# A change to a kernel

A Trainium2 kernel in raw Bass. Each change is traced through the code before it is run; then its result is given, and at the end why.

## The inputs

From the reference program:

~~~python
D_MODEL = 2048
BATCH = 1
SEQ = 256
DEPTH = 1
MEM_LEN = 256
MEM_HEADS = 4
MEM_HEAD_DIM = D_MODEL // MEM_HEADS
BLOCK_Q = 128
SB_HEADS = 8
SB_HEAD_DIM = D_MODEL // 16
SB_WIDTH = SB_HEADS * SB_HEAD_DIM
DIFF_HEADS = 8
DIFF_V_DIM = D_MODEL // 16
DIFF_QK_DIM = DIFF_V_DIM // 2
DIFF_Q_WIDTH = DIFF_HEADS * 2 * DIFF_QK_DIM
DIFF_WIDTH = DIFF_HEADS * DIFF_V_DIM
MIX_WIDTH = SB_WIDTH + DIFF_WIDTH
IN_SPLITS = (SB_WIDTH, SB_WIDTH, SB_WIDTH, DIFF_Q_WIDTH, DIFF_Q_WIDTH, DIFF_WIDTH)
IN_WIDTH = sum(IN_SPLITS)
ROPE_DIM = DIFF_QK_DIM // 4
ROPE_THETA = 500000.0
PEER_HEADS = 8
N_KEYS = 128
N_EXPERTS = N_KEYS * N_KEYS
PEER_TOPK = 16
PEER_QUERY_DIM = 256
PEER_HALF = PEER_QUERY_DIM // 2
PEER_TOKEN_BLOCK = 128
LN_EPS = 1e-5
RMS_EPS = 1e-6
DEEPNORM_ALPHA = (2 * DEPTH) ** 0.25
DEEPNORM_BETA = (8 * DEPTH) ** -0.25
kernel_name = "hybrid_stickbreak_diffattn_peer_deepnorm"
_drawn_inputs = setup_inputs
def setup_inputs(seed: int = 0) -> dict:
    key = jax.random.key(seed)
    ks = jax.random.split(key, 24)
    f32 = jnp.float32
    beta = DEEPNORM_BETA
    nrm = lambda k, shape: jax.random.normal(k, shape, dtype=f32)
    col_scale = jnp.concatenate([jnp.ones((2 * SB_WIDTH,), f32), beta * jnp.ones((SB_WIDTH,), f32),
                                 jnp.ones((2 * DIFF_Q_WIDTH,), f32), beta * jnp.ones((DIFF_WIDTH,), f32)])
    mkv_scale = jnp.concatenate([jnp.ones((D_MODEL,), f32), beta * jnp.ones((D_MODEL,), f32)])
    return {
        "x": nrm(ks[0], (BATCH, SEQ, D_MODEL)),
        "mem": nrm(ks[1], (BATCH, MEM_LEN, D_MODEL)),
        "w_in": nrm(ks[2], (DEPTH, D_MODEL, IN_WIDTH)) * (D_MODEL ** -0.5) * col_scale,
        "sb_norm_gain": 1.0 + 0.02 * nrm(ks[3], (DEPTH, SB_HEADS, SB_HEAD_DIM)),
        "df_lambda": 0.1 * nrm(ks[4], (DEPTH, 4, DIFF_QK_DIM)),
        "df_subln_gain": 1.0 + 0.02 * nrm(ks[5], (DEPTH, DIFF_V_DIM)),
        "w_o": nrm(ks[6], (DEPTH, MIX_WIDTH, D_MODEL)) * (MIX_WIDTH ** -0.5) * beta,
        "ln1_gain": 1.0 + 0.02 * nrm(ks[7], (DEPTH, D_MODEL)),
        "ln1_bias": 0.02 * nrm(ks[8], (DEPTH, D_MODEL)),
        "w_mq": nrm(ks[9], (DEPTH, D_MODEL, D_MODEL)) * (D_MODEL ** -0.5),
        "w_mkv": nrm(ks[10], (DEPTH, D_MODEL, 2 * D_MODEL)) * (D_MODEL ** -0.5) * mkv_scale,
        "w_mo": nrm(ks[11], (DEPTH, D_MODEL, D_MODEL)) * (D_MODEL ** -0.5) * beta,
        "ln2_gain": 1.0 + 0.02 * nrm(ks[12], (DEPTH, D_MODEL)),
        "ln2_bias": 0.02 * nrm(ks[13], (DEPTH, D_MODEL)),
        "w_pq": nrm(ks[14], (DEPTH, D_MODEL, PEER_HEADS * PEER_QUERY_DIM)) * (D_MODEL ** -0.5),
        "peer_sub_keys": nrm(ks[15], (DEPTH, 2, N_KEYS, PEER_HALF)) * (PEER_HALF ** -0.5),
        "peer_u": nrm(ks[16], (DEPTH, N_EXPERTS, D_MODEL)) * (D_MODEL ** -0.5),
        "peer_v": nrm(ks[17], (DEPTH, N_EXPERTS, D_MODEL)) * beta,
        "ln3_gain": 1.0 + 0.02 * nrm(ks[18], (DEPTH, D_MODEL)),
        "ln3_bias": 0.02 * nrm(ks[19], (DEPTH, D_MODEL)),
    }
def setup_inputs(seed=0):
    import zlib
    import numpy as np
    out = dict(_drawn_inputs(seed))
    spreads = {}
    factors = {'df_lambda': 3.234,
     'ln3_gain': 23.036,
     'ln3_bias': 23.541,
     'df_subln_gain': 2.676,
     'sb_norm_gain': 2.927}
    for name, (base, spread) in spreads.items():
        noise = np.random.default_rng([zlib.crc32(name.encode()), seed]).standard_normal(out[name].shape)
        drawn = base * np.exp(spread * noise) if base else spread * noise
        out[name] = __import__('jax').numpy.asarray(drawn.astype(out[name].dtype))
    for name, factor in factors.items():
        out[name] = (out[name] * factor).astype(out[name].dtype)
    return out
~~~

## The kernel

This version passes the check below. Parts that the changes do not touch are left out, as marked.

~~~python
import math
from contextlib import ExitStack
import concourse.bass as bass
from concourse import mybir
F32 = mybir.dt.float32
F32R = mybir.dt.float32r
U32 = mybir.dt.uint32
ALU = mybir.AluOpType
ACT = mybir.ActivationFunctionType
AX_X = mybir.AxisListType.X
P = 128
BANK = 512
NEG_BIG = -1.0e30
NEG_MAX = -3.0e38
ROPE_THETA = 500000.0
LAMBDA_INIT = 0.8 - 0.6 * math.exp(-0.3 * 0)
LN_EPS, RMS_EPS = 1e-5, 1e-6
ALPHA = 2.0 ** 0.25
class Steps:
    def __init__(self, eng, sem):
        self.eng, self.sem, self.base, self.n = eng, sem, 0, 0
    def did(self, ins):
        ins.then_inc(self.sem, 1)
        self.n += 1
    def wait(self, but=0):
        self.eng.wait_ge(self.sem, self.base + self.n - but)
    def enter(self, i, per):
        self.start, self.per = self.base + self.n, per
        self.base, self.n = self.start + i * per, 0
    def leave(self, times):
        assert self.n == self.per, (self.n, self.per)
        self.base, self.n = self.start + times * self.per, 0
def layer_program(nc, x, mem, w_in, sb_gain, df_lambda, df_gain, w_o, ln1_g, ln1_b, w_mq, w_mkv,
                  w_mo, ln2_g, ln2_b, w_pq, sub_keys, peer_u, peer_v, ln3_g, ln3_b, rope, out):
    D = x.shape[2]
    NT = x.shape[1] // P
    T = NT * P
    KB = D // P
    SK = 2
    NS = KB // SK
    NP = D // BANK
    SBH, DH = sb_gain.shape[1], sb_gain.shape[2]
    SBW = SBH * DH
    QD = df_lambda.shape[2]
    ROT = rope.shape[1] // 2
    PH = w_pq.shape[2] // (2 * P)
    NKEY = sub_keys.shape[2]
    TOPK = 16
    MH = 4
    MB = KB // MH
    SB_SCALE, DF_SCALE, M_SCALE = DH ** -0.5, QD ** -0.5, (D // MH) ** -0.5
    assert (P, T, KB, NP) == (DH, 2 * P, 16, 4) and NKEY == P and PH == SBH == 8
    x_rows = x[0].rearrange("(t p) n -> p t n", p=P)
    mem_rows = mem[0].rearrange("(t p) n -> p t n", p=P)
    out_rows = out[0].rearrange("(t p) n -> p t n", p=P)
    gates_dram = nc.dram_tensor("gates_scratch", (P * P * T,), F32, kind="Internal").ap()
    x2_dram = nc.dram_tensor("x2_scratch", (P, NT * D), F32, kind="Internal").ap()
    gates_by_one = gates_dram.rearrange("(e one) -> e one", one=1)
    gates_by_expert = gates_dram.rearrange("(e t) -> e t", t=T)
    with ExitStack() as ctx:
        def sb(name, cols, dt=F32):
            return ctx.enter_context(nc.sbuf_tensor(name, [P, cols], dt))
        def sem(name):
            return ctx.enter_context(nc.semaphore(name))
        RC = NT * D
        RAW, SPLIT = 8, 4
        SC = SK * BANK
        base = -(-nc.sbuf_base // 32) * 32
        TEMPS = 5632
        arena = sb("arena", 7 * RC + (RAW + 2 * SPLIT) * SC + TEMPS)
        def at(name, col, cols, dt=F32):
            return nc.alloc_sbuf_tensor_at(name, [P, cols], dt, offset=base + 4 * col)
        RING = (RAW + 2 * SPLIT) * SC
        HOME = {0: RING, 2: RING + RC, 4: RING + 2 * RC, 6: RING + 3 * RC, 1: RING + 4 * RC, 3: RING + 5 * RC,
                5: RING + 6 * RC}
        TA = RING + 7 * RC
        r0, r1, r2, r3, r4, r5, r6 = [at(f"region{n}", HOME[n], RC) for n in range(7)]
        p0, p1, p3, p4 = [at(f"parts{n}", HOME[n], RC, F32R) for n in (0, 1, 3, 4)]
        ring = at("weight_ring", 0, RING)
        ta = at("temps", TA, TEMPS)
        ta_parts = at("temp_parts", TA, TEMPS, F32R)
        split_ring = at("split_ring", RAW * SC, 2 * SPLIT * SC, F32R)
        def blocks(r):
            return r[:, :].rearrange("p (k t) -> p k t", k=KB)
        def rows(r):
            return r[:, :].rearrange("p (t n) -> p t n", t=NT)
        def parts(hi, lo):
            return [[r[:, k * T:(k + 1) * T] for k in range(KB)] for r in (hi, lo)]
        def mixed_rest(k):
            kind, b, hh = k // SBH, k % SBH // 2, k % 2
            c = kind * D + hh * SBW + b * T
            return p3[:, c:c + T]
        xT = memT = parts(p0, p4)
        mixedT = [parts(p1, p3)[0], [mixed_rest(k) for k in range(KB)]]
        x1T = coT = x2T = parts(p1, p3)
        mixed_lo = p3[:, :].rearrange("p (m h n) -> p m h n", m=2, h=2)
        cqT = blocks(r0)
        sb_v, df_v = rows(r2)[:, :, 0:SBW], rows(r2)[:, :, SBW:D]
        z1 = rows(r0)
        x1 = rows(r2)
        df_qk = rows(r3)
        gain_b, bias_b = r4[:, 0:D], r4[:, D:2 * D]
        x_in, mkT, x2 = rows(r5), blocks(r5), rows(r5)
        mem_in, mv, key_scores = rows(r6), rows(r6), rows(r6)
        def slots(r, n, first=0):
            return [r[:, (first + s) * SC:(first + s + 1) * SC] for s in range(n)]
        raw, w_hi, w_lo = slots(ring, RAW), slots(split_ring, SPLIT), slots(split_ring, SPLIT, SPLIT)
        UW = KB // 2 * P
        US = 3
        UNITS = 2 * NKEY
        NATIVE = 2 * 3 * NT * PH
        u_raw = [at(f"u_raw{s}", HOME[5] + s * UW, UW) for s in range(US)]
        u_t = [at(f"u_turned{s}", HOME[5] + (US + s) * UW, UW) for s in range(US)]
        u_lo = [at(f"u_lo{s}", HOME[5] + (US + s) * UW, UW, F32R) for s in range(US)]
        u_hi = [at(f"u_hi{s}", HOME[5] + (2 * US + s) * UW, UW, F32R) for s in range(US)]
        xw = r0
        E = at("experts", 0, NKEY * T)
        HALF, QTR = D // 2, D // 4
        v_raw = [r5[:, s * HALF:(s + 1) * HALF] for s in range(4)]
        v_hi, v_lo = [[p3[:, (4 * n + s) * QTR:(4 * n + s + 1) * QTR] for s in range(4)] for n in range(2)]
        e_hi, e_lo = [[ta_parts[:, 4096 + (2 * n + s) * T:4096 + (2 * n + s + 1) * T] for s in range(2)]
                      for n in range(2)]
        g_ring = [ta[:, 5120 + s * T:5120 + (s + 1) * T] for s in range(2)]
        gain3_b, bias3_b = ta[:, 0:D], ta[:, D:2 * D]
        x2_back = rows(r1)
        def by_mixed(a):
            return a.rearrange("p (h k q s) -> p h k q s", h=2, q=4, s=32)
        def mixed_parts(q):
            return [(slice((2 * q + n) * T, (2 * q + n + 1) * T), 2 * (q % 2) + n) for n in range(2)]
        y_out = rows(r0)
        ident = sb("ident", P)
        before = sb("before", P)
        neg_after = sb("neg_after", P)
        neg_ones = sb("neg_ones", P)
        causal = sb("causal", T)
        rope_cs = sb("rope_cs", NT * 2 * ROT)
        sbg = sb("sbg", SBW)
        dfg = sb("dfg", DH)
        keysT = sb("keysT", 2 * NKEY)
        iota = sb("iota", TOPK)
        small = sb("small", 128)
# ... lines 142 to 146 left out
        HR = ROT // 2
        k_st = ta[:, 0:512]
        df_st = ta[:, 512:1536].rearrange("p (t q c) -> p t q c", t=NT, q=2)
        ZC = 3 * P
# ... lines 151 to 184 left out
        ps = ctx.enter_context(nc.psum_tensor("ps", [P, 8, BANK], F32))
        def bank(b, n=1):
            return ps[:, b:b + n, :].rearrange("p b c -> p (b c)")
# ... lines 188 to 200 left out
        s_ready, stick_ready = sem("s_ready"), sem("stick_ready")
        smax_ready, p_ready, wexp_in, wexp_out = sem("smax_ready"), sem("p_ready"), sem("wexp_in"), sem("wexp_out")
        w_ready, pw_ready = sem("w_ready"), sem("pw_ready")
        o_ready, pT_ready, pT_copied = sem("o_ready"), sem("pT_ready"), sem("pT_copied")
        ss_ready, ms_ready, rms_ready, o_normed = sem("ss_ready"), sem("ms_ready"), sem("rms_ready"), sem("o_normed")
        do_ready, oT_ready, oT_hi, oT_copied = sem("do_ready"), sem("oT_ready"), sem("oT_hi"), sem("oT_copied")
        z_landed, gb_landed = sem("z_landed"), sem("gb_landed")
        var_ready, rstd_ready, x_ready = sem("var_ready"), sem("rstd_ready"), sem("x_ready")
        cs_ready, cmax_ready, cp_ready, cn_ready = sem("cs_ready"), sem("cmax_ready"), sem("cp_ready"), sem("cn_ready")
        cT_ready, cT_copied = sem("cT_ready"), sem("cT_copied")
        co_ready, co_hi, co_copied = sem("co_ready"), sem("co_hi"), sem("co_copied")
        keys_landed, keysT_ready, keysT_copied = sem("keys_landed"), sem("keysT_ready"), sem("keysT_copied")
        ks_ready, ks_copied = sem("ks_ready"), sem("ks_copied")
        spilled, x2_landed = sem("spilled"), sem("x2_landed")
        zeros_set, zeroed, g_added = sem("zeros_set"), sem("zeroed"), sem("g_added")
        top_ready, gexp_ready, gate_ready = sem("top_ready"), sem("gexp_ready"), sem("gate_ready")
        u_landed = [sem(f"u_landed{s}") for s in range(US)]
        u_turned, u_hi_ready, u_lo_ready, u_used = sem("u_turned"), sem("u_hi_ready"), sem("u_lo_ready"), sem("u_used")
        gelu_ready = sem("gelu_ready")
        g_landed, e_scaled = [sem(f"g_landed{s}") for s in range(2)], sem("e_scaled")
        v_landed = [sem(f"v_landed{s}") for s in range(4)]
        e_hi_ready, e_lo_ready, v_hi_ready, v_lo_ready = sem("e_hi_ready"), sem("e_lo_ready"), sem("v_hi_ready"), sem("v_lo_ready")
        v_used = sem("v_used")
        waited = sem("waited")
        y_ready, y_stored = sem("y_ready"), sem("y_stored")
        PS = 2 * NS
        IN_PAIRS = w_in.shape[2] // (2 * BANK)
        MKV0 = IN_PAIRS
        WO0 = MKV0 + w_mkv.shape[2] // (2 * BANK)
        MQ0 = WO0 + NP // 2
        MO0 = MQ0 + NP // 2
        PQ0 = MO0 + NP // 2
        BODIES = SBH // 2
        CREDIT = 2
        HELD = 3
        QUERY_LOADS = PQ0 * (PS // RAW)
        block = ctx.enter_context(nc.Block())
        @block.sync
        def _(sp):
            def load_x(qs):
                for q in qs:
                    cols = slice(q * BANK, (q + 1) * BANK)
                    sp.dma_start(x_in[:, :, cols], x_rows[:, :, cols]).then_inc(x_landed[q], 16)
            def load_pair(w, i, pair, first=False):
                for j in range(PS):
                    if not (first and j < RAW):
                        sp.wait_ge(lo_ready, pair * PS + (j + 1 - RAW))
                    cols = w[0][:, bass.ds(i * 2 * BANK + (j // NS) * BANK, BANK)]
                    src = cols.rearrange("(s k p) n -> s p k n", s=NS, p=P)[j % NS]
                    dst = raw[j % RAW].rearrange("p (k n) -> p k n", k=SK)
                    sp.dma_start(dst, src).then_inc(w_landed[j % RAW], 16)
                    if first and j == 1:
                        load_x(range(2, NP))
            load_x(range(2))
# ... lines 255 to 261 left out
            def load_query_weights(pair, js):
                rows_of = w_pq[0].rearrange("(m q k s) n -> m q s k n", m=2, q=4, k=KB // 2)
                for j in js:
                    sp.wait_ge(lo_ready, (PQ0 + pair) * PS + (j + 1 - RAW))
                    m, k = j % NS // 4, SK * (j % 4)
                    cols = slice((2 * pair + j // NS) * BANK, (2 * pair + j // NS + 1) * BANK)
                    for q in range(4):
                        dst = raw[j % RAW][32 * q:32 * q + 32, :].rearrange("p (k n) -> p k n", k=SK)
                        sp.dma_start(dst, rows_of[m][q][:, k:k + SK, cols]).then_inc(w_landed[j % RAW], 16)
# ... lines 271 to 274 left out
            load_query_weights(1, range(PS))
            def load_u(i, h, slot):
                src = peer_u[0][bass.ds(i * P, P), h * (D // 2):(h + 1) * (D // 2)]
                src = src.rearrange("(c r) (q x) -> q r c x", c=4, q=4)
                for q in range(4):
                    dst = u_raw[slot][32 * q:32 * q + 32, :].rearrange("p (c x) -> p c x", c=4)
                    sp.dma_start(dst, src[q]).then_inc(u_landed[slot], 16)
            sp.wait_ge(spilled, 16)
            sp.wait_ge(turned, 32)
            for u in range(US):
                load_u(u // 2, u % 2, u)
            for u in range(US, 8):
                sp.wait_ge(u_turned, u - US + 1)
                load_u(u // 2, u % 2, u % US)
            with sp.Fori(0, (UNITS - 8) // 6 - 0) as n:
                for k in range(6):
                    u = 8 + k
                    sp.wait_ge(u_turned, n * 6 + (u - US + 1))
                    load_u(n * 3 + u // 2, u % 2, u % US)
            for u in range(8 + (UNITS - 8) // 6 * 6, UNITS):
                sp.wait_ge(u_turned, u - US + 1)
                load_u(u // 2, u % 2, u % US)
            def load_gates(i, b):
                sp.dma_start(g_ring[b], gates_by_expert[bass.ds(i * P, P), :]).then_inc(g_landed[b], 16)
            def load_v(i, b, first=False):
                for n in range(2):
                    if first:
                        sp.wait_ge(u_turned, UNITS)
                        if 2 * b + n == 3:
                            sp.wait_ge(u_used, UNITS)
                    else:
                        sp.wait_ge(v_lo_ready, i * 4 + (2 * n + 2 - 8))
                    sp.dma_start(v_raw[2 * b + n], peer_v[0][bass.ds(i * NKEY, NKEY), n * HALF:(n + 1) * HALF])\
                        .then_inc(v_landed[2 * b + n], 16)
# ... lines 309 to 311 left out
            for b in range(2):
                load_v(b, b, first=True)
            sp.wait_ge(u_used, UNITS)
            for t in range(NT):
                for c in range(8):
# ... lines 317 to 330 left out
        def _(pe):
            def turn(src, group, nth):
                if nth >= 4:
                    pe.wait_ge(turned_taken, nth - 3)
                for k in (2 * group, 2 * group + 1):
                    for t in range(NT):
                        c = (k % 2) * T + t * P
                        m = nc.tensor.transpose(ps[:, 4 + nth % 4, c:c + P], src[:, t, k * P:(k + 1) * P], ident[:, :])
                m.then_inc(turned, 1)
# ... lines 340 to 365 left out
            def panel(kind, s, pair, acts):
                slices(kind, range(s * NS, (s + 1) * NS), pair, acts, s, 1)
            def section(kind, first_pair, pairs, acts):
                with pe.Fori(first_pair, first_pair + pairs) as pair:
                    for s in range(2):
                        panel(kind, s, pair, acts)
            def rest_of_pair(pair, acts):
                slices("cols", range(4, NS), pair, acts, 0, 1)
                panel("cols", 1, pair, acts)
# ... lines 375 to 391 left out
            def attention_body(b, kind):
# ... lines 393 to 395 left out
                for hh in range(2):
# ... lines 397 to 399 left out
                    nc.tensor.matmul(ps[:, 2 + hh, T:ZC], k_st[:, hh * T + P:(hh + 1) * T], r1[:, bass.ds(q0 + P, P)],
                                     start=True, stop=True).then_inc(z_ready, 1)
                pe.wait_ge(df_staged, b + 1)
                pe.wait_ge(pT_copied, b * 2 + CREDIT)
# ... lines 404 to 421 left out
                for hh in range(2):
# ... lines 423 to 425 left out
                    nc.tensor.matmul(ps[:, 2 + hh, P:T], neg_ones[:, :], sp_z[hh][:, T:ZC], start=False, stop=True,
                                     skip_group_check=True).then_inc(stick_ready, 1)
                slices(kind, range(4, 8), pair, memT, 0, 0)
                for hh in range(2):
# ... lines 430 to 470 left out
            def turn_norm(src, nth, first_chunk, pair, acts, chunks):
                for g in range(8):
                    if g % chunks == 0:
                        pe.wait_ge(x_ready, first_chunk + g // 2 + chunks // 2)
                    turn(src, g, nth + g)
                    if g in (3, 7):
                        pe.wait_ge(turned_lo_ready, nth - 16 + g // 2 + 1)
                        slices("cols", range(g // 2 - 1, g // 2 + 1), pair, acts, 0, 1)
                pe.wait_ge(turned_taken, nth + 8)
                pe.wait_ge(turned_lo_ready, nth - 8)
# ... lines 481 to 497 left out
            for g in range(KB // 2):
# ... lines 499 to 507 left out
                m.then_inc(co_ready, 1)
            pe.wait_ge(co_copied, KB // 2)
            section("rows", MO0, NP // 2, coT)
            pe.wait_ge(keys_landed, 16)
# ... lines 512 to 514 left out
            pe.wait_ge(keysT_copied, 1)
            turn_norm(x2, 24, 4, PQ0, x2T, 4)
            def key_products(pair, s):
                pe.wait_ge(proj_taken, pair * 2 + s + 1 + CREDIT)
                pe.wait_ge(ks_copied, pair * 2 + s - 2 * PQ0 + CREDIT - 1)
                for t in range(NT):
                    for n in range(4):
                        m = nc.tensor.matmul(ps[:, 4 + 2 * s + t, n * P:(n + 1) * P], pq_st[s][:, n, t * P:(t + 1) * P],
                                             keysT[:, (n % 2) * NKEY:(n % 2 + 1) * NKEY], start=True, stop=True)
                m.then_inc(ks_ready, 1)
            for pair in range(PQ0, PQ0 + NP // 2):
                slices("cols", range(4 if pair == PQ0 else 0, NS), pair, x2T, 0, 1)
                slices("cols", range(8, 10), pair, x2T, 1, 1)
                key_products(pair, 0)
                slices("cols", range(10, 16), pair, x2T, 1, 1)
                key_products(pair, 1)
            def native_unit(i, h, slot, b):
                pe.wait_ge(u_turned, i * 2 + (h + 1))
                for k in range(KB // 2):
                    kk = h * (KB // 2) + k
                    m = nc.tensor.matmul(ps[:, b, 0:T], u_t[slot][:, k * P:(k + 1) * P], xw[:, kk * T:(kk + 1) * T],
                                         start=kk == 0, stop=kk == KB - 1)
                m.then_inc(u_used, 1)
            def split_unit(i, h, slot, b):
                pe.wait_ge(u_lo_ready, i * 2 + (h + 1 - NATIVE))
                for k in range(KB // 2):
                    kk = h * (KB // 2) + k
                    c = slice(k * P, (k + 1) * P)
                    for n, (u, x) in enumerate(((u_hi[slot], x2T[0]), (u_hi[slot], x2T[1]), (u_lo[slot], x2T[0]))):
                        m = nc.tensor.matmul(ps[:, b, 0:T], u[:, c], x[kk], start=kk == 0 and n == 0,
                                             stop=kk == KB - 1 and n == 2)
                m.then_inc(u_used, 1)
            def expert_block(unit_kind, i, b):
                pe.wait_ge(gelu_ready, i + 1)
                for h in range(2):
                    unit_kind(i, h, (2 * b + h) % US, b)
            with pe.Fori(0, NATIVE // 6) as n:
                for b in range(3):
                    expert_block(native_unit, n * 3 + b, b)
            with pe.Fori(0, (UNITS - NATIVE) // 6) as n:
                for b in range(3):
                    expert_block(split_unit, n * 3 + (NATIVE // 2 + b), b)
            for i in range(NKEY - NKEY % 3, NKEY):
                expert_block(split_unit, i, i % 3)
            def products(t, q, b, first=False):
                c = slice(t * P, (t + 1) * P)
                for n, (e, v) in enumerate(((e_hi[b], v_hi[q]), (e_hi[b], v_lo[q]), (e_lo[b], v_hi[q]))):
                    m = nc.tensor.matmul(ps[:, 4 * t + q, :], e[:, c], v, start=first and n == 0, stop=False,
                                         skip_group_check=True)
                return m
            def last_block(i, b):
                pe.wait_ge(e_lo_ready, i + 1)
                for t in range(NT):
                    for q in range(4):
                        if t == 0:
                            pe.wait_ge(v_lo_ready, i * 4 + (q + 1))
                        m = products(t, q, b)
                    m.then_inc(v_used, 2)
            def mix_block(i, b, first=False):
                for q in range(4):
                    if q == 0:
                        pe.wait_ge(e_lo_ready, i + 1)
                    pe.wait_ge(v_lo_ready, i * 4 + (q + 1))
                    for t in range(NT):
                        m = products(t, q, b, first)
                    m.then_inc(v_used, 1)
            pe.wait_ge(gelu_ready, NKEY + HELD)
            for b in range(2):
                mix_block(b, b, first=b == 0)
# ... lines 584 to 589 left out
        def _(act):
# ... lines 591 to 601 left out
            def copy_turned(dst, nth, groups):
                for g in groups:
                    act.wait_ge(turned, nth + g + 1)
                    nc.scalar.activation(dst[:, g * 2 * T:(g + 1) * 2 * T], ps[:, 4 + (nth + g) % 4, :],
                                         ACT.Copy).then_inc(turned_hi, 1)
            def copy_turned_whole(dst, nth, whole_of):
                for g in range(8):
                    act.wait_ge(turned, nth + g + 1)
                    nc.scalar.activation(dst[:, g * 2 * T:(g + 1) * 2 * T], ps[:, 4 + g % 4, :], ACT.Copy)\
                        .then_inc(turned_hi, 1)
                    if whole_of is whole and g >= 4:
                        act.wait_ge(turned_lo_ready, g - 3)
                    nc.scalar.activation(whole_of[g % len(whole_of)], ps[:, 4 + g % 4, :], ACT.Copy)\
                        .then_inc(turned_taken, 1)
            def split_hi(pair, js, start=False):
                for j in js:
                    nth = pair * (PS // RAW) + j // RAW + 1
                    if isinstance(pair, int) and nth > QUERY_LOADS:
                        act.wait_ge(w_landed[j % RAW], QUERY_LOADS * 16 + (nth - QUERY_LOADS) * 64)
                    else:
                        act.wait_ge(w_landed[j % RAW], nth * 16)
                    if not start:
                        act.wait_ge(w_used, pair * PS + (j + 1 - SPLIT))
                    nc.scalar.activation(w_hi[j % SPLIT], raw[j % RAW], ACT.Copy).then_inc(hi_ready, 1)
            def take(kind, dst, col, pair, s, b0):
                act.wait_ge(w_used, pair * PS + (s + 1) * NS)
                if kind == "rows":
                    nc.scalar.activation(dst[:, :, bass.ds(col, BANK)], ps[:, b0:b0 + 2, :],
                                         ACT.Copy).then_inc(proj_taken, 1)
                else:
                    nc.scalar.activation(dst[:, bass.ds(col, 2 * BANK)], bank(b0, 2), ACT.Copy).then_inc(proj_taken, 1)
            def split_pair(pair, take_panel=lambda s: None):
                for s in range(2):
                    split_hi(pair, range(4 + 8 * s, 11 + 8 * s))
                    take_panel(s)
                    split_hi(pair, [11 + 8 * s])
            def section(kind, dst, first_pair, pairs, width=BANK):
                with act.Fori(0, pairs) as i:
                    split_pair(i + first_pair,
                               lambda s: take(kind, dst, (i * 2 + s) * width, i + first_pair, s, 2 * s))
# ... lines 642 to 651 left out
            def attention_body(b, kind):
                for hh in range(2):
                    act.wait_ge(dfT_ready, b * 2 + hh + 1)
                    nc.scalar.activation(dfT[hh], ps[:, 4 + hh, :], ACT.Copy).then_inc(dfT_copied, 1)
                pair = b + MKV0
                for hh in range(2):
# ... lines 658 to 687 left out
                for hh in range(2):
                    act.wait_ge(pT_ready, b * 2 + hh + 1)
                    nc.scalar.activation(pT[hh], ps[:, 4 + hh, 0:ZC], ACT.Copy).then_inc(pT_copied, 1)
                split_hi(pair, range(12, 16))
                act.wait_ge(do_ready, b + 1)
# ... lines 693 to 696 left out
                act.wait_ge(oT_ready, b * 2 + 1)
                nc.scalar.activation(p1[:, bass.ds(b * 2 * T, 2 * T)], ps[:, 2, :], ACT.Copy).then_inc(oT_hi, 1)
                split_hi(pair, range(16, 19))
                take(kind, dst, i * 2 * width + width, pair, 1, 0)
                split_hi(pair, [19])
                act.wait_ge(oT_ready, b * 2 + 2)
                nc.scalar.activation(p1[:, bass.ds(b * 2 * T + SBH * T, 2 * T)], ps[:, 7, :],
                                     ACT.Copy).then_inc(oT_hi, 1)
            act.preload_act_table_set("natural_log_exp_and_others")
            for first, kind in ((0, "cols"), (BODIES // 2, "rows")):
# ... lines 707 to 721 left out
            for h in range(MH):
                act.wait_ge(cT_ready, h + 1)
                nc.scalar.activation(c_pT[:, h, :, :], ps[:, h, :].rearrange("p (m q) -> p m q", m=NT),
                                     ACT.Copy).then_inc(cT_copied, 1)
            for g in range(KB // 2):
                act.wait_ge(co_ready, g + 1)
# ... lines 728 to 731 left out
            act.wait_ge(keysT_ready, 1)
            nc.scalar.activation(keysT[:, :], ps[:, 7, 0:2 * NKEY], ACT.Copy).then_inc(keysT_copied, 1)
            copy_turned_whole(p1, 24, [xw[:, g * 2 * T:(g + 1) * 2 * T] for g in range(8)])
            def gates(n):
                act.wait_ge(top_ready, n + 1)
                nc.scalar.activation(top, top, ACT.Exp, bias=ntop, accum_out=gsum).then_inc(gexp_ready, 1)
            for i in range(NP // 2):
                def take_scores(s):
                    act.wait_ge(ks_ready, i * 2 + s + 1)
                    nc.scalar.activation(key_scores[:, :, bass.ds((i * 2 + s) * BANK, BANK)],
                                         ps[:, 4 + 2 * s:6 + 2 * s, :], ACT.Copy).then_inc(ks_copied, 1)
                def take_queries(s):
                    act.wait_ge(w_used, (PQ0 + i) * PS + (s + 1) * NS)
                    if s == 0:
                        act.wait_ge(ks_copied, i * 2 + CREDIT)
                    nc.scalar.activation(pq_st[s].rearrange("p b t -> p (b t)"), bank(2 * s, 2),
                                         ACT.Copy).then_inc(proj_taken, 1)
                if i == 0:
                    split_hi(PQ0, range(4, 11))
                    take_queries(0)
                    split_hi(PQ0, [11])
                    take_scores(0)
                    split_hi(PQ0, range(12, 16))
                    split_hi(PQ0, range(16, 19))
                    take_queries(1)
                    split_hi(PQ0, [19])
                    take_scores(1)
                    split_hi(PQ0, range(20, 24))
                else:
                    split_hi(PQ0 + i, range(8, 11))
                    take_queries(0)
                    split_hi(PQ0 + i, [11])
                    take_scores(0)
                    split_hi(PQ0 + i, range(12, 16))
                    take_queries(1)
                    take_scores(1)
            def take_hidden(i, b):
                act.wait_ge(u_used, i * 2 + 2)
                nc.scalar.activation(E[:, bass.ds(i * T, T)], ps[:, b, 0:T], ACT.Gelu).then_inc(gelu_ready, 1)
            def unit_hi(u, slot):
                act.wait_ge(u_turned, u + 1)
                nc.scalar.activation(u_hi[slot][:, :], u_t[slot][:, :], ACT.Copy).then_inc(u_hi_ready, 1)
            act.preload_act_table_set("gelu_and_others")
            with act.Fori(0, NT * PH - 1) as n:
                for b in range(3):
                    take_hidden(n * 3 + b, b)
                    if b == 1:
                        gates(n)
            i = NATIVE // 2 - 3
            take_hidden(i, 0)
            unit_hi(NATIVE, 0)
            take_hidden(i + 1, 1)
            gates(NT * PH - 1)
            unit_hi(NATIVE + 1, 1)
            unit_hi(NATIVE + 2, 2)
            take_hidden(i + 2, 2)
            act.preload_act_table_set("gelu_and_others")
            with act.Fori(0, (UNITS - NATIVE) // 6) as n:
                for b in range(3):
                    for h in range(2):
                        unit_hi(n * 6 + (NATIVE + 3 + 2 * b + h), (2 * b + h) % US)
                    take_hidden(n * 3 + (NATIVE // 2 + b), b)
            unit_hi(UNITS - 1, (UNITS - 1) % US)
            for i in range(NKEY - NKEY % 3, NKEY):
                take_hidden(i, i % 3)
            def expert_parts(i, b, first=False):
                act.wait_ge(e_scaled, i + 1)
                if not first:
                    act.wait_ge(v_used, i * 4 - 4)
                nc.scalar.activation(e_hi[b], E[:, bass.ds(i * T, T)], ACT.Copy).then_inc(e_hi_ready, 1)
            def v_parts(pair, b, first=False, last=False):
                i = pair * 2 + b
                for q in range(4):
                    if q % 2 == 0:
                        act.wait_ge(v_landed[2 * b + q // 2], pair * 16 + 16)
                    if not first:
                        act.wait_ge(v_used, i * 4 + (q - 3))
                    nc.scalar.activation(v_hi[q], v_raw[2 * b + q // 2][:, q % 2 * QTR:(q % 2 + 1) * QTR],
                                         ACT.Copy).then_inc(v_hi_ready, 1)
                    if q == 1 and not last:
                        expert_parts(i + 1, 1 - b, first)
            act.wait_ge(u_used, UNITS)
            expert_parts(0, 0, True)
            v_parts(0, 0, first=True)
            v_parts(0, 1)
            with act.Fori(1, NKEY // 2 - 1) as pair:
                for b in range(2):
                    v_parts(pair, b)
            v_parts(NKEY // 2 - 1, 0)
            v_parts(NKEY // 2 - 1, 1, last=True)
        @block.gpsimd
        def _(pool):
# ... lines 824 to 843 left out
            ZW = 2048
# ... lines 845 to 851 left out
            def power(src, dst, nth):
                pool.wait_ge(ms_ready, nth)
                nc.gpsimd.tensor_tensor(dst, src, nhalf, ALU.pow).then_inc(rms_ready, 1)
            def attention_body(b):
                pool.wait_ge(z_ready, b * 2 + 2)
                pool.wait_ge(dfT_ready, b * 2 + 2)
                stage(b + 1)
                powers(b)
            def stage(b):
                nc.gpsimd.tensor_copy(k_st, r1[:, bass.ds(b * 2 * T + SBH * T, 2 * T)]).then_inc(k_staged, 1)
                src = df_qk.rearrange("p t (q c) -> p t q c", q=2)[:, :, :, bass.ds(b * 2 * P, 2 * P)]
                for t in range(NT):
                    m = nc.gpsimd.tensor_copy(df_st[:, t], src[:, t])
                m.then_inc(df_staged, 1)
            def powers(b):
                power(ss, rs, b * 2 + 1)
                power(dss, drs, b * 2 + 2)
# ... lines 869 to 899 left out
            def carry_wait():
                pool.sem_inc(waited, 1)
            for n in range(NT * PH):
                pool.wait_ge(gate_ready, n + 1)
# ... lines 904 to 906 left out
                for j in range(n * TOPK, (n + 1) * TOPK):
                    pool.indirect_dma_start(gates_by_one, bass.IndirectOffsetOnAxis(ap=idx_all[:, j:j + 1], axis=0),
                                            gate_all[:, j:j + 1], None, compute_op=ALU.add).then_inc(g_added, 16)
            pool.wait_ge(u_used, UNITS)
            pool.dma_start(gain3_b, ln3_g[0].partition_broadcast(P)).then_inc(gb_landed, 16)
            pool.dma_start(bias3_b, ln3_b[0].partition_broadcast(P)).then_inc(gb_landed, 16)
# ... lines 913 to 916 left out
        def _(dve):
            steps = Steps(dve, dve_step)
            def chain(ins):
                steps.did(ins)
                steps.wait()
            def turned_lo(dst, nth, groups):
                for g in groups:
                    hi, lo = [r[:, g * 2 * T:(g + 1) * 2 * T] for r in dst]
                    dve.wait_ge(turned_hi, nth + g + 1)
                    nc.vector.tensor_tensor(lo, ps[:, 4 + (nth + g) % 4, :], hi.bitcast(F32),
                                            ALU.subtract).then_inc(turned_taken, 1)
            def split_lo(pair, js):
                for j in js:
                    dve.wait_ge(hi_ready, pair * PS + j + 1)
                    nc.vector.tensor_tensor(w_lo[j % SPLIT], raw[j % RAW], w_hi[j % SPLIT].bitcast(F32),
                                            ALU.subtract).then_inc(lo_ready, 1)
# ... lines 933 to 969 left out
            def rms_norm(b, nth, src_bank, sums, root, gain_of, dst):
                dve.wait_ge(ss_ready, nth)
                nc.vector.tensor_scalar(sums, sums, 1.0 / DH, RMS_EPS, ALU.mult, ALU.add).then_inc(ms_ready, 1)
                dve.wait_ge(rms_ready, nth)
                for c in range(4):
                    m = nc.vector.scalar_tensor_tensor(out=dst[:, c, :], in0=ps[:, src_bank, c * P:(c + 1) * P],
                                                       scalar=root[:, c:c + 1], in1=gain_of(c // 2),
                                                       op0=ALU.mult, op1=ALU.mult)
                m.then_inc(o_normed, 1)
            def attention_body(b):
# ... lines 980 to 1001 left out
                for hh in range(2):
                    dve.wait_ge(stick_ready, b * 2 + hh + 1)
                    nc.vector.tensor_tensor(e_z[hh], e_z[hh], ps[:, 2 + hh, 0:ZC], ALU.add).then_inc(wexp_in, 1)
                for hh in range(2):
                    dve.wait_ge(wexp_out, b * 2 + hh + 1)
# ... lines 1007 to 1030 left out
            def mixed_rests(b, kind, src_bank):
                dve.wait_ge(oT_hi, b * 2 + kind + 1)
                nc.vector.tensor_tensor(mixed_lo[:, kind, :, bass.ds(b * T, T)],
                                        ps[:, src_bank, :].rearrange("p (h t) -> p h t", h=2),
                                        p1[:, bass.ds(b * 2 * T + kind * SBH * T, 2 * T)].bitcast(F32)
                                        .rearrange("p (h t) -> p h t", h=2), ALU.subtract).then_inc(oT_copied, 1)
# ... lines 1037 to 1040 left out
            def residual(z, x_old, first_pair):
                with dve.Fori(0, NP // 2) as i:
                    steps.enter(i, 2)
                    for s in range(2):
# ... lines 1045 to 1048 left out
                        nc.vector.scalar_tensor_tensor(out=z[:, :, cols], in0=x_old[:, :, cols], scalar=ALPHA,
                                                       in1=ps[:, 2 * s:2 * s + 2, :], op0=ALU.mult,
                                                       op1=ALU.add).then_inc(proj_taken, 1)
                        split_lo(i + first_pair, [11 + 8 * s])
                        dve.wait_ge(proj_taken, i * 2 + (2 * first_pair + s + 1 + CREDIT))
# ... lines 1054 to 1057 left out
            def norm(z, dst, nth):
# ... lines 1059 to 1061 left out
                steps.wait()
                nc.vector.tensor_scalar(veps, mvar[:, :, 1], LN_EPS, None, ALU.add).then_inc(var_ready, 1)
                dve.wait_ge(gb_landed, (32, 32 + 16 + 128)[nth])
                for q in range(NP):
# ... lines 1066 to 1096 left out
            for h in range(MH):
# ... lines 1098 to 1102 left out
                m.then_inc(cn_ready, 1)
            for g in range(KB // 2):
                hi, lo = [r[:, g * 2 * T:(g + 1) * 2 * T] for r in (p1, p3)]
                dve.wait_ge(co_hi, g + 1)
                nc.vector.tensor_tensor(lo, ps[:, 4 + g % 4, :], hi.bitcast(F32), ALU.subtract).then_inc(co_copied, 1)
            residual(x1, x1, MO0)
            norm(x1, x2, 1)
            split_lo(PQ0, range(4, 2 * PS))
            def turn_unit(u, slot, nth, held=True):
                dve.wait_ge(u_landed[slot], nth * 64)
                if held:
                    dve.wait_ge(u_used, u - (US - 1))
                nc.vector.transpose(u_t[slot][:, :].rearrange("p (k c r) -> p c k r", k=KB // 2, c=4),
                                    u_raw[slot][:, :].rearrange("p (c k s) -> p c k s", c=4, k=KB // 2)).then_inc(u_turned, 1)
            def unit_lo(u, slot):
                dve.wait_ge(u_hi_ready, u - (NATIVE - 1))
                nc.vector.tensor_tensor(u_lo[slot][:, :], u_t[slot][:, :], u_hi[slot][:, :].bitcast(F32),
                                        ALU.subtract).then_inc(u_lo_ready, 1)
            def retrieve(n, turn):
                both = [slice(s * NKEY, (s + 1) * NKEY) for s in range(2)]
                first = [slice(16 * s, 16 * s + 8) for s in range(2)]
                second = [slice(16 * s + 8, 16 * s + 16) for s in range(2)]
                nc.vector.tensor_copy(sc, r6[:, bass.ds(n * 2 * NKEY, 2 * NKEY)])
                dve.drain()
                for s in range(2):
                    nc.vector.max(val[:, first[s]], sc[:, both[s]])
                dve.drain()
                for s in range(2):
                    nc.vector.match_replace(sc_left[:, both[s]], val[:, first[s]], sc[:, both[s]], NEG_MAX)
                for s in range(2):
                    nc.vector.max_index(ix[:, first[s]], val[:, first[s]], sc[:, both[s]])
                turn(0)
                dve.drain()
                for s in range(2):
                    nc.vector.max(val[:, second[s]], sc_left[:, both[s]])
                dve.drain()
                for s in range(2):
                    nc.vector.max_index(ix[:, second[s]], val[:, second[s]], sc_left[:, both[s]])
                grid = lambda a: a.rearrange("p (i j) -> p i j", j=TOPK)
                nc.vector.tensor_tensor(grid(cand), val[:, 0:16].unsqueeze(2).to_broadcast([P, TOPK, TOPK]),
                                        val[:, 16:32].unsqueeze(1).to_broadcast([P, TOPK, TOPK]), ALU.add)
                turn(1)
                dve.drain()
# ... lines 1146 to 1171 left out
                dve.drain()
                nc.vector.tensor_reduce(picked, grid(hot_v), AX_X, ALU.add)
                dve.drain()
                nc.vector.scalar_tensor_tensor(out=idxf, in0=picked[:, 0:16], scalar=float(NKEY),
                                               in1=picked[:, 16:32], op0=ALU.mult, op1=ALU.add)
                turn(5)
                dve.wait_ge(gexp_ready, n + 1)
                nc.vector.reciprocal(gsum, gsum)
                dve.drain()
                nc.vector.tensor_scalar(idx_all[:, bass.ds(n * TOPK, TOPK)], idxf, float(T), token[:, bass.ds(n, 1)],
                                        ALU.mult, ALU.add)
                nc.vector.tensor_scalar(gate_all[:, bass.ds(n * TOPK, TOPK)], top, gsum, None, ALU.mult)\
                    .then_inc(gate_ready, 1)
            for u in range(US):
                turn_unit(u, u, 1, held=False)
            dve.wait_ge(ks_copied, NP + CREDIT)
            with dve.Fori(0, NT * PH - 1) as n:
                retrieve(n, lambda k: turn_unit(n * 6 + (US + k), k % US, n * 2 + (2 + k // US)))
            def turn_last(k):
                n = NT * PH - 1
                turn_unit(n * 6 + (US + k), k % US, n * 2 + (2 + k // US))
                if k >= 4:
                    unit_lo(NATIVE + k - 4, k - 4)
            retrieve(NT * PH - 1, turn_last)
            with dve.Fori(0, (UNITS - NATIVE) // 6) as n:
                for k in range(6):
                    u = NATIVE + US + k
                    turn_unit(n * 6 + u, u % US, n * 2 + (u // US + 1))
                    unit_lo(n * 6 + (u - 1), (u - 1) % US)
            u = UNITS - 1
            turn_unit(u, u % US, u // US + 1)
            unit_lo(u - 1, (u - 1) % US)
            unit_lo(u, u % US)
            def scale(i, b):
                dve.wait_ge(g_landed[b], i // 2 * 16 + 16 if isinstance(i, int) else i * 8 + (16 - 8 * b))
                now = E[:, bass.ds(i * T, T)]
                nc.vector.tensor_tensor(now, now, g_ring[b], ALU.mult).then_inc(e_scaled, 1)
            def rests(i, b, last=False):
                dve.wait_ge(e_hi_ready, i + 1)
                nc.vector.tensor_tensor(e_lo[b], E[:, bass.ds(i * T, T)], e_hi[b].bitcast(F32), ALU.subtract)\
                    .then_inc(e_lo_ready, 1)
                if not last:
                    scale(i + 1, 1 - b)
                for q in range(4):
                    dve.wait_ge(v_hi_ready, i * 4 + (q + 1))
                    nc.vector.tensor_tensor(v_lo[q], v_raw[2 * b + q // 2][:, q % 2 * QTR:(q % 2 + 1) * QTR],
                                            v_hi[q].bitcast(F32), ALU.subtract).then_inc(v_lo_ready, 1)
            dve.wait_ge(gelu_ready, NKEY + HELD)
            scale(0, 0)
            with dve.Fori(0, NKEY // 2 - 1) as i:
                for b in range(2):
                    rests(i * 2 + b, b)
            rests(NKEY - 2, 0)
            rests(NKEY - 1, 1, last=True)
            for t in range(NT):
                dve.wait_ge(v_used, NKEY * 4 - 2 + 2 * t)
                if t == 0:
                    dve.wait_ge(x2_landed, 256)
# ... lines 1230 to 1238 left out
                chain(nc.vector.bn_aggr(mvar[:, t, :], stats[:, t].rearrange("p q c -> p (q c)")))
                nc.vector.tensor_scalar(veps[:, t:t + 1], mvar[:, t, 1:2], LN_EPS, None, ALU.add).then_inc(var_ready, 1)
                dve.wait_ge(gb_landed, 208)
                halves_of = [slice(n * D // 2, (n + 1) * D // 2) for n in range(2)]
# ... lines 1243 to 1246 left out
                for n, c in enumerate(halves_of):
                    steps.wait(but=1 - n)
                    nc.vector.scalar_tensor_tensor(out=y_out[:, t, c], in0=y_out[:, t, c], scalar=rstd[:, t:t + 1],
                                                   in1=bias3_b[:, c], op0=ALU.mult, op1=ALU.add).then_inc(y_ready, 1)
_INS = ["x", "mem", "w_in", "sb_norm_gain", "df_lambda", "df_subln_gain", "w_o", "ln1_gain", "ln1_bias",
        "w_mq", "w_mkv", "w_mo", "ln2_gain", "ln2_bias", "w_pq", "peer_sub_keys", "peer_u", "peer_v",
        "ln3_gain", "ln3_bias"]
def rope_table(tokens, rot):
    import numpy as np
    half = rot // 2
    freq = np.power(np.float32(ROPE_THETA), -np.arange(half, dtype=np.float32) * np.float32(2.0) / np.float32(rot))
    ang = np.arange(tokens, dtype=np.float32)[:, None] * freq.astype(np.float32)[None, :]
    cos, sin = np.cos(ang), np.sin(ang)
    return np.concatenate([cos, cos, -sin, sin], axis=1).astype(np.float32)
def kernel(**inputs):
# ... lines 1262 to 1268 left out
    args = [nc.dram_tensor(n, a.shape, mybir.dt.from_np(a.dtype), kind="ExternalInput").ap()
            for n, a in arrays.items()]
    out = nc.dram_tensor("out_dram", (1, tokens, width), F32, kind="ExternalOutput").ap()
# ... lines 1272 to 1274 left out
~~~

## The check

Each version is built for the chip and then run in the instruction-level simulator with its race detector on. The run must end, and the outputs must be finite and agree with the reference within bounds. A version can fail by a data race, a semaphore race, a deadlock, NaN or inf, wrong values, a read of memory that it has not written, or a refusal by the build. The simulator fills memory that was never written with NaN and refuses most reads of bytes that still belong to an earlier tile.

## Change 1, to the kernel above

~~~diff
--- before.py
+++ after.py
@@ -114,6 +114,7 @@
         u_lo = [at(f"u_lo{s}", HOME[5] + (US + s) * UW, UW, F32R) for s in range(US)]
         u_hi = [at(f"u_hi{s}", HOME[5] + (2 * US + s) * UW, UW, F32R) for s in range(US)]
         xw = r0
+        x_both = at("x_both_parts", HOME[1], 2 * RC, F32R)[:, :].rearrange("p (n k t) -> p k n t", n=2, k=KB)
         E = at("experts", 0, NKEY * T)
         HALF, QTR = D // 2, D // 4
         v_raw = [r5[:, s * HALF:(s + 1) * HALF] for s in range(4)]
@@ -216,12 +217,12 @@
         top_ready, gexp_ready, gate_ready = sem("top_ready"), sem("gexp_ready"), sem("gate_ready")
         u_landed = [sem(f"u_landed{s}") for s in range(US)]
         u_turned, u_hi_ready, u_lo_ready, u_used = sem("u_turned"), sem("u_hi_ready"), sem("u_lo_ready"), sem("u_used")
-        gelu_ready = sem("gelu_ready")
+        gelu_ready, s_taken, s_summed = sem("gelu_ready"), sem("s_taken"), sem("s_summed")
         g_landed, e_scaled = [sem(f"g_landed{s}") for s in range(2)], sem("e_scaled")
         v_landed = [sem(f"v_landed{s}") for s in range(4)]
         e_hi_ready, e_lo_ready, v_hi_ready, v_lo_ready = sem("e_hi_ready"), sem("e_lo_ready"), sem("v_hi_ready"), sem("v_lo_ready")
         v_used = sem("v_used")
-        waited = sem("waited")
+        waited, waited_act = sem("waited"), sem("waited_act")
         y_ready, y_stored = sem("y_ready"), sem("y_stored")
         PS = 2 * NS
         IN_PAIRS = w_in.shape[2] // (2 * BANK)
@@ -540,9 +541,10 @@
                 for k in range(KB // 2):
                     kk = h * (KB // 2) + k
                     c = slice(k * P, (k + 1) * P)
-                    for n, (u, x) in enumerate(((u_hi[slot], x2T[0]), (u_hi[slot], x2T[1]), (u_lo[slot], x2T[0]))):
-                        m = nc.tensor.matmul(ps[:, b, 0:T], u[:, c], x[kk], start=kk == 0 and n == 0,
-                                             stop=kk == KB - 1 and n == 2)
+                    nc.tensor.matmul(ps[:, b, :].rearrange("p (n t) -> p n t", n=2), u_hi[slot][:, c], x_both[:, kk],
+                                     start=kk == 0, stop=False, skip_group_check=True)
+                    m = nc.tensor.matmul(ps[:, b, 0:T], u_lo[slot][:, c], x2T[0][kk], start=False, stop=kk == KB - 1,
+                                         skip_group_check=True)
                 m.then_inc(u_used, 1)
             def expert_block(unit_kind, i, b):
                 pe.wait_ge(gelu_ready, i + 1)
@@ -768,6 +770,14 @@
             def take_hidden(i, b):
                 act.wait_ge(u_used, i * 2 + 2)
                 nc.scalar.activation(E[:, bass.ds(i * T, T)], ps[:, b, 0:T], ACT.Gelu).then_inc(gelu_ready, 1)
+            def take_first(i, b):
+                act.wait_ge(u_used, i * 2 + 2)
+                nc.scalar.activation(E[:, bass.ds(i * T, T)], ps[:, b, 0:T], ACT.Copy).then_inc(s_taken, 1)
+            def take_summed(i):
+                act.wait_ge(s_summed, i - (NATIVE // 2 - 1))
+                act.sem_inc(waited_act, 1)
+                now = E[:, bass.ds(i * T, T)]
+                nc.scalar.activation(now, now, ACT.Gelu).then_inc(gelu_ready, 1)
             def unit_hi(u, slot):
                 act.wait_ge(u_turned, u + 1)
                 nc.scalar.activation(u_hi[slot][:, :], u_t[slot][:, :], ACT.Copy).then_inc(u_hi_ready, 1)
@@ -788,12 +798,14 @@
             act.preload_act_table_set("gelu_and_others")
             with act.Fori(0, (UNITS - NATIVE) // 6) as n:
                 for b in range(3):
-                    for h in range(2):
-                        unit_hi(n * 6 + (NATIVE + 3 + 2 * b + h), (2 * b + h) % US)
-                    take_hidden(n * 3 + (NATIVE // 2 + b), b)
+                    unit_hi(n * 6 + (NATIVE + 3 + 2 * b), (2 * b) % US)
+                    take_first(n * 3 + (NATIVE // 2 + b), b)
+                    unit_hi(n * 6 + (NATIVE + 4 + 2 * b), (2 * b + 1) % US)
+                    take_summed(n * 3 + (NATIVE // 2 + b))
             unit_hi(UNITS - 1, (UNITS - 1) % US)
             for i in range(NKEY - NKEY % 3, NKEY):
-                take_hidden(i, i % 3)
+                take_first(i, i % 3)
+                take_summed(i)
             def expert_parts(i, b, first=False):
                 act.wait_ge(e_scaled, i + 1)
                 if not first:
@@ -1118,6 +1130,10 @@
                 dve.wait_ge(u_hi_ready, u - (NATIVE - 1))
                 nc.vector.tensor_tensor(u_lo[slot][:, :], u_t[slot][:, :], u_hi[slot][:, :].bitcast(F32),
                                         ALU.subtract).then_inc(u_lo_ready, 1)
+            def add_halves(i, b):
+                dve.wait_ge(s_taken, i - (NATIVE // 2 - 1))
+                now = E[:, bass.ds(i * T, T)]
+                nc.vector.tensor_tensor(now, now, ps[:, b, T:2 * T], ALU.add).then_inc(s_summed, 1)
             def retrieve(n, turn):
                 both = [slice(s * NKEY, (s + 1) * NKEY) for s in range(2)]
                 first = [slice(16 * s, 16 * s + 8) for s in range(2)]
@@ -1197,11 +1213,15 @@
                 for k in range(6):
                     u = NATIVE + US + k
                     turn_unit(n * 6 + u, u % US, n * 2 + (u // US + 1))
+                    if k % 2 == 1:
+                        add_halves(n * 3 + (NATIVE // 2 + k // 2), k // 2)
                     unit_lo(n * 6 + (u - 1), (u - 1) % US)
             u = UNITS - 1
             turn_unit(u, u % US, u // US + 1)
             unit_lo(u - 1, (u - 1) % US)
             unit_lo(u, u % US)
+            for i in range(NKEY - NKEY % 3, NKEY):
+                add_halves(i, i % 3)
             def scale(i, b):
                 dve.wait_ge(g_landed[b], i // 2 * 16 + 16 if isinstance(i, int) else i * 8 + (16 - 8 * b))
                 now = E[:, bass.ds(i * T, T)]
~~~

### Trace

1. Hunks in order.
 - `x_both`: an F32R view at `HOME[1]`, 2·RC columns, viewed as p k n t.
 - New semaphores `s_taken`, `s_summed`, `waited_act`.
 - `split_unit`: three 256-column matmuls become one of 512 columns into `ps[:, b, :]` and one of 256 into `ps[:, b, 0:T]`, banks 0 to 2.
 - ACT: `take_first` (PSUM to E, inc `s_taken`) and `take_summed` (Gelu in place, inc `gelu_ready`).
 - ACT split loop: the second `unit_hi` moves after `take_first`, and `take_summed` closes each block; the tail changes likewise.
 - DVE: `add_halves` (E += `ps[:, b, T:2T]`, inc `s_summed`), placed at odd k in the loop and for the tail blocks.

2. Does `x_both` name the right bytes? RC = 2·2048 = 4096. `HOME[1]` = RING+4RC and `HOME[3]` = RING+5RC, so p1 and p3 are adjacent. 2·16·256 = 8192 = 2·RC, so the rearrange divides. `x_both[:, kk]` is [P, 2, 256] with outer step 4096; n=0 is p1 column kk·256 and n=1 is p3 column kk·256. `x2T = parts(p1, p3)` slices the same columns. No space is added, because it is placed over existing bytes. The old code already read both `x2T[0]` and `x2T[1]` in the first split unit, behind the same waits, so the two views were filled by then under the same addresses. The outer step is a free-dimension step and stays inside this view, so the Trainium skill's warning about steps past a tensor's row does not apply.

3. Who overwrites p1 or p3 while PE still reads? `v_hi` and `v_lo` lie in p3. The first `v_parts` comes after `act.wait_ge(u_used, UNITS)`, and `v_lo` waits on `v_hi_ready`. `x2_back` is r1; SP has `sp.wait_ge(u_used, UNITS)` before its last loads. The last increment of `u_used` sits on unit 255's last matmul, which follows all reads of `x_both`. Closed.

4. Is the matmul legal? Moving size is 2·256 = 512, output 512 fp32 = 2048 bytes, one bank. The PSUM page of the Trainium skill sets exactly that limit. `products` already runs F32R matmuls with 512 moving columns. Moving and output both have shape [P, 2, 256]. The stationary operand is [P, 128] F32R.

5. Are the accumulation bits right? Block 48: h=0, k=0 gives kk=0, start=True, which clears the bank's bits and sets them for 512 columns. The next matmul, `u_lo` by `x2T[0][0]` with start=False, adds in 0:T. For kk=1..15 both add. Left half: hi·hi + lo·hi. Right half: hi·lo. Their sum is the old three products. Only one start per bank per block occurs, and stale right-half data from earlier users is overwritten. The right half never gets a stop=True; the skill says `last_mm` has no effect on hardware, and both matmuls carry `skip_group_check=True`. The mixing banks are likewise accumulated with `stop=False` throughout and are read at the end.

6. Is bank reuse ordered? `expert_block` waits `gelu_ready >= i+1`; HELD = 3, so block i needs Gelus through i-3. Block 51 waits 52 = 3+49, which includes block 48's. That Gelu follows `s_summed` 1, whose increment is on the DVE read of the right half, which itself followed ACT's read of the left half. Both reads of bank 0 are therefore complete before PE writes it. Blocks 48, 49, 50 wait on Gelus 45, 46, 47, done by the native loop and `take_hidden(i + 2, 2)`.

7. Can ACT and DVE hit one bank together? `add_halves(i)` waits `s_taken >= i-47`, attached to ACT's completed read of bank b. ACT's next PSUM read is block i+1, bank b+1, after `take_summed(i)`. PE is by then at most in the other banks. No collision.

8. Does the new order deadlock? First trip, n=0. Before it: `unit_hi` 96, 97, 98 and `unit_lo` 96, 97.
 DVE: turn 99 (`u_used` 97, unit 96), lo 98, turn 100 (`u_used` 98, unit 97), then `add_halves(48)` waits `s_taken` 1.
 ACT: hi 99 (`u_turned` 100, met), `take_first(48)` (`u_used` 98, met) gives `s_taken` 1. Then hi 100 (`u_turned` 101, met), and `take_summed(48)` waits `s_summed` 1.
 DVE: add 48, lo 99 (hi 99 done), turn 101 (`u_used` 99: unit 98 needs lo 98, done), lo 100 (hi 100 done).
 ACT b=1: hi 101 (`u_turned` 102, met), `take_first(49)` needs `u_used` 100, unit 99, lo 99 done.
 DVE: turn 102 (`u_used` 100), add 49, lo 101. ACT: hi 102 (`u_turned` 103, met), sum 49. No cycle.
 
9. Middle trip, n=10, b=2: block 80. ACT: hi 163, `take_first(80)` on `u_used` 162, hi 164, sum 80 on `s_summed` 33. DVE k=4: turn 163, lo 162; k=5: turn 164 (`u_used` 162), add 80 on `s_taken` 33, lo 163. Hi 163 precedes `take_first(80)`, so lo 163 is free. The pattern matches the first trip.

10. Last trip and tail. (256-96)//6 = 26 trips, blocks 48..125. n=25, b=2: hi 253, first 125 (`u_used` 252), hi 254, sum 125. DVE k=5: turn 254, add 125, lo 253. Then turn 255 needs `u_used` 253: unit 252 has lo 252 from k=4, and block 126 needs `gelu_ready` 127, i.e. Gelu 123. Lo 254 and lo 255 follow hi 254 and hi 255, which stand before `take_first(126)`. Add 126 waits `s_taken` 79, the 79th `take_first`; add 127 waits 80. Block 127 waits `gelu_ready` 128 = 3+125, Gelu 124. ACT alternates first, summed; DVE adds 126 then 127. It ends. The final `gelu_ready` is 3+128 = 131 = NKEY+HELD, as both PE and DVE wait for.

11. Is delaying `unit_hi` unsafe for slots? hi 100 writes `u_hi[1]`, last read by PE unit 97 and by lo 97. Turn 100 waited `u_used` 98 and came after lo 97 on DVE, and hi 100 waits for turn 100. Turn 103 rewrites `u_t[1]` only after `u_used` 101, so after hi 100 was read by PE and its remainder taken. Closed.

12. Is E ordered? `take_first` write, `s_taken`, DVE in-place add, `s_summed`, ACT in-place Gelu, `gelu_ready`; each handoff is on a completion semaphore. E spans 32768 columns, ending at `HOME[1]`, so it never touches p1. It covers r0 from block 64, while `xw` is last read in block 47. r6 begins at block 112, whose `take_first` waits on `u_used` and so, through PE's `u_lo_ready` wait, on DVE work after the last `retrieve`. `act.sem_inc(waited_act, 1)` stands between wait and activation; the sequencer handles it in order, and nothing waits on it.

13. Are operands and counters sound? `add_halves` has one SBUF and one PSUM input and fp32 SBUF output, which respects the one-PSUM-input rule. Copy is a filler in every activation set, so the gelu set serves both calls. `s_taken` and `s_summed` each have one incrementing engine and one waiting engine. Three extra semaphores join roughly a hundred-odd; some declarations are left out, and the core has 256, of which some are reserved.

14. Weighing. The riskiest new access is DVE's read of `ps[:, b, T:2 * T]` beside PE and ACT. It is closed by `dve.wait_ge(s_taken, ...)` before it and by the chain through `take_summed` into `pe.wait_ge(gelu_ready, i + 1)` after it. Counts match at both ends and the sum is the same three products. What remains is the unstopped right half and the left-out lines. The forecast is a pass.

Verdict before the run: it passes the check (chance of passing: 88 in 100).

### Result

The version read memory that it had not written, or went out of bounds.

~~~text
RuntimeError: Attempt to read data for sbuf tensor x_both_parts_76 (id: 34) accessed memory that's potentially conflicting with
  - parts1_57 (line 72, 
~~~

## Trying a fix

The message, cut after "line 72,", says that a read through `x_both_parts` meets bytes that still belong to `parts1`. The change adds `x_both` as a separate tensor at `HOME[1]`, and nothing ever writes through it. `copy_turned_whole(p1, 24, ...)` fills the high parts through `parts1`; the low parts are likely filled through `parts3`. The first `split_unit` matmul then reads `x_both[:, kk]`. Step 2 compared addresses and order only, but the check also follows which tensor last wrote a byte. A repair that keeps the wide matmul has to give writers and reader one tensor, because its one moving operand spans both regions. Declaring it where `p1` and `p3` are made covers every writer, left-out ones too; changing only the printed writer would leave `parts3` owning the low half. The change adds no other alias.

~~~diff
--- before.py
+++ after.py
@@ -76,5 +76,7 @@
         TA = RING + 7 * RC
         r0, r1, r2, r3, r4, r5, r6 = [at(f"region{n}", HOME[n], RC) for n in range(7)]
-        p0, p1, p3, p4 = [at(f"parts{n}", HOME[n], RC, F32R) for n in (0, 1, 3, 4)]
+        p0, p4 = [at(f"parts{n}", HOME[n], RC, F32R) for n in (0, 4)]
+        p13 = at("parts1_3", HOME[1], 2 * RC, F32R)
+        p1, p3 = [p13[:, n * RC:(n + 1) * RC] for n in range(2)]
         ring = at("weight_ring", 0, RING)
         ta = at("temps", TA, TEMPS)
@@ -115,5 +117,5 @@
         u_hi = [at(f"u_hi{s}", HOME[5] + (2 * US + s) * UW, UW, F32R) for s in range(US)]
         xw = r0
-        x_both = at("x_both_parts", HOME[1], 2 * RC, F32R)[:, :].rearrange("p (n k t) -> p k n t", n=2, k=KB)
+        x_both = p13[:, :].rearrange("p (n k t) -> p k n t", n=2, k=KB)
         E = at("experts", 0, NKEY * T)
         HALF, QTR = D // 2, D // 4
~~~

`p1`, `p3` and `x_both` become views of one tensor with the same addresses, so the wide matmul reads bytes that its own tensor wrote. No space is added. The risk is that `p1` and `p3` are now sliced views: every printed use slices them again, which works for other views, but a left-out line might need a tensor. A second fault could also show in the accumulation without a stop or in the new handoffs, though the counts recounted well. Chance of passing: 85 in 100.

The patched version passed the check.

The run confirms that reading through the tensor behind `p1` and `p3` is enough for this check. No left-out use of `p1` or `p3` made the build or the run fail. The line that fills the low parts is left out, so it stays an inference that they were written through `parts3`; the message as printed names `parts1` only. The patched version was not run on a chip. The patch moves no address, adds no wait and changes no instruction: the program does what it did before, and only the ownership check is satisfied. The wide matmul is kept.

## Why change 1 failed

The rule that decides the case is the simulator's own: most reads of SBUF bytes are accepted only through the tensor that last wrote them, even at the same address. Before the change, `x2T[0]` and `x2T[1]` were slices of the tensors that the writers used. The `u_lo_ready` wait before the reads was never at fault. By the code, a chip would read the right bytes in either version; a chip run of either: not run.

The trace in hindsight. Step 2 went wrong. It computed the addresses correctly, then closed on "the two views were filled by then under the same addresses", without asking which tensor had written the bytes. The printed code answers: `x_both_parts` appears in one line, its creation, and no printed instruction writes through it. The printed expert phase otherwise reads through the writer's tensor: `u_t` is written and read as `u_turned`, although `u_lo` shares its bytes.

Step 6 has a small slip. ACT's native loop makes NT * PH - 1 = 15 trips and ends at Gelu 44; Gelus 45, 46 and 47 come from `take_hidden(i, 0)`, `take_hidden(i + 1, 1)` and `take_hidden(i + 2, 2)`. The wait counts hold regardless. The unstopped right half of step 5, which step 14 left as a risk, passed the check in the patched version.

To carry over. When a change adds an `alloc_sbuf_tensor_at` view over live bytes and reads through it, check that the last write to every byte it reads goes through that same tensor. Matching addresses do not satisfy this simulator, so derive joint views from one allocation.
